# A change to a kernel

A Trainium2 kernel in Tile for eight cores. Each change is traced through the code before it is run; then its result is given, and at the end why.

## The inputs

From the reference program:

~~~python
D_MODEL = 2048
BATCH = 1
SEQ = 256
DEPTH = 1
H_A = 8
KV_A = 2
HPG_A = H_A // KV_A
HD_A = 128
L_CMP = 32
STRIDE_CMP = 16
L_SEL = 64
N_SEL = 8
WIN_A = 512
H_B = 8
KV_B = 2
HPG_B = H_B // KV_B
HD_B = 64
WIN_B = 128
H_C = 4
HD_C = 128
BLK_C = 256
TOPK_C = 3
Q_BLOCK = 128
GATHER_CHUNK = 64
N_GROUPS = 4
EXP_PER_GROUP = 8
N_EXPERTS = N_GROUPS * EXP_PER_GROUP
D_EXPERT = 256
TOPK_EXPERT = 2
LN_EPS = 1e-5
NEG_INF = -1e30
Q_A_W = H_A * HD_A
KV_A_W = 3 * 2 * KV_A * HD_A
GATE_A_W = 3 * H_A
Q_B_W = H_B * HD_B
KV_B_W = KV_B * HD_B
C_W = H_C * HD_C
MERGE_W = 3 * D_MODEL
IN_WIDTHS = (Q_A_W, KV_A_W, GATE_A_W, Q_B_W, KV_B_W, KV_B_W, C_W, C_W, C_W, MERGE_W)
D_IN = sum(IN_WIDTHS)
kernel_name = 'hybrid_nsa_swa_moba_hmoe'
~~~

The reference program's inputs, by name, type and shape, before any split over the cores:

~~~text
x: bfloat16 [1, 256, 2048]
w_in: bfloat16 [1, 2048, 11032]
nsa_cmp_pos: bfloat16 [1, 2, 32, 128]
nsa_cmp_w: bfloat16 [1, 2, 32, 128, 128]
sink_b: bfloat16 [1, 8]
w_br_a: bfloat16 [1, 1024, 2048]
w_br_b: bfloat16 [1, 512, 2048]
w_br_c: bfloat16 [1, 512, 2048]
w_out: bfloat16 [1, 2048, 2048]
ln1_g: bfloat16 [1, 2048]
ln1_b: bfloat16 [1, 2048]
w_group: bfloat16 [1, 2048, 4]
b_group: bfloat16 [1, 4]
w_router: bfloat16 [1, 2048, 32]
b_router: bfloat16 [1, 32]
w_gate: bfloat16 [1, 32, 2048, 256]
w_up: bfloat16 [1, 32, 2048, 256]
w_down: bfloat16 [1, 32, 256, 2048]
ln2_g: bfloat16 [1, 2048]
ln2_b: bfloat16 [1, 2048]
~~~

## The kernel

This version passes the check below. Parts that the changes do not touch are left out, as marked.

~~~python
import contextlib
import numpy as np
import ml_dtypes
from concourse import mybir
import concourse.bass as bass
BF = mybir.dt.bfloat16
F32 = mybir.dt.float32
ACT = mybir.ActivationFunctionType
ALU = mybir.AluOpType
AX = mybir.AxisListType
ds = bass.ds
CORES = ("core_a", "core_b", "hbm")
G8 = [list(range(8))]
ALPHA = 2.0 ** 0.25
EPS = 1e-5
NEG = -1e30
CAP = 64
WBUFS = 12
INF = 4
BIAS_W = 128 + 256 + 15 + 15 + 256 + 256
def input_shard_spec():
    return {
        "w_br_a": (None, None, CORES),
        "w_br_b": (None, None, CORES),
        "w_br_c": (None, None, CORES),
        "w_out": (None, CORES, None),
        "w_gate": (None, CORES, None, None),
        "w_up": (None, CORES, None, None),
        "w_down": (None, CORES, None, None),
    }
def _bias_table():
    out = np.zeros((8, 128, BIAS_W), np.float32)
    t0 = np.arange(128)[:, None]
    t1 = t0 + 128
    s = np.arange(256)[None, :]
    cpos = 16 * np.arange(15)[None, :] + 31
    for h in range(8):
        a = 2.0 ** -(h + 1)
        c = 2.0 ** (-2.0 * ((h // 2) + 1))
        tq = t0 + 128 * (h % 2)
        parts = [
# ... lines 42 to 48 left out
        out[h] = np.concatenate(parts, 1)
    return out.astype(ml_dtypes.bfloat16)
def _const_table():
    i = np.arange(128)
    r, c = i[:, None], i[None, :]
    return np.concatenate(
        [np.eye(128), np.tile(np.repeat(np.arange(CAP), 4)[None, :], (128, 1)), (r < c % 32) & (r < 32), (r < 32) & (c >= 0), r == c // 32], 1
    ).astype(np.float32).astype(ml_dtypes.bfloat16)
def _f32_table():
    i = np.arange(128)
    same = (i[:, None] % 32 == i[None, :] % 32) / 2048.0
    return np.concatenate([np.eye(128), same], 1).astype(np.float32)
def _index_table():
    out = np.zeros((8, 16), np.int32)
    out[:, 0] = [1536, 1792, 2048, 2304, 1024, 1280, 768, 3096]
    out[:, 1] = [2584, 2968, 0, 384, 3352, 3736, 4120, 4504]
    out[:, 2] = [2 + 16, 2 + 16, 2 + 16, 3 + 16, 3 + 16, 3 + 16, 12, 13]
    for pid in range(8):
        for r in range(8):
            m3 = 3 if pid in (2, 3) else 0
            out[pid, 3 + r] = ((pid + r // 2) & (3 - m3)) + (m3 & (r % 3))
    return out
def _scale_table():
    out = np.ones((8, 128, 8), np.float32)
    a, b = 128.0 ** -0.5, 0.125
    for core, scales in {6: {0: a, 1: a}, 0: {2: b, 3: b, 4: b}, 1: {2: b}, 2: {2: a, 3: a, 4: a}, 3: {2: a, 3: a, 4: a},
                         4: {2: a, 3: a, 4: a}, 5: {2: a}}.items():
        for j, v in scales.items():
            out[core, :, j] = v
    out[:, :, 5] = np.arange(128) >= 31
    return out
def kernel(tc, ins, outs):
    nc = tc.nc
    SYNC = mybir.DependencyInfo(mybir.DependencyClass.Sync, mybir.DependencyReason.DATA)
# ... lines 83 to 87 left out
    with contextlib.ExitStack() as es:
        wp = es.enter_context(tc.sbuf_pool(name="wp", bufs=WBUFS))
        one = es.enter_context(tc.sbuf_pool(name="one", bufs=1))
        psp = es.enter_context(tc.psum_pool(name="psp", bufs=8))
        def bank(name, shape, dt=F32):
            return psp.tile(shape, dt, name=name, tag="bank")
        def wtile(name, shape):
            return wp.tile(shape, BF, name=name, tag="w")
        stream = []
        tiny = []
        def wload(out, in_, inflight=3):
            if tiny:
                tload(*tiny.pop(0))
            d = nc.sync.dma_start(out=out, in_=in_)
            if len(stream) >= inflight:
                tc.add_manual_dep(d.ins, stream[-inflight].ins.name, SYNC, reason="pace")
            stream.append(d)
            return d
        def sload(out, in_):
            nc.scalar.dma_start(out=out, in_=in_)
        def tload(out, in_):
            nc.sync.dma_start(out=out, in_=in_)
        xn = one.tile([128, 2, 2048], BF, name="xn", tag="N")
        xv = ins["x"][0].rearrange("(c p) d -> p c d", p=128)
        cb = one.tile([128, 512 + 4 * CAP], BF, name="cb")
        sload(cb[:, 0:128], cb_d[:, 0:128])
        for c in range(2):
            for hb in range(2):
                sload(xn[:, c, hb * 1024:hb * 1024 + 1024], xv[:, c, hb * 1024:hb * 1024 + 1024])
        idb, iot = cb[:, 0:128], cb[:, 128:128 + 4 * CAP]
        tri, ones, selq = [cb[:, 128 + 4 * CAP + i * 128:256 + 4 * CAP + i * 128] for i in range(3)]
        sc = one.tile([128, 8], F32, name="sc")
        class Regs:
            def __init__(self, eng):
                self.pid = eng.partition_id()
                self.made = {}
            def __getattr__(self, k):
                if k not in self.made:
                    sa, pid = nc.s_assert_within, self.pid
                    self.made[k] = {
                        "grp": lambda: sa(pid >> 2, 0, 1),
                        "hlf": lambda: sa(pid >> 1, 0, 3),
                        "par": lambda: sa(pid & 1, 0, 1),
                        "six": lambda: sa((self.hlf + 1) >> 2, 0, 1),
                        "two": lambda: sa((self.hlf + 3) >> 2, 0, 1),
                        "mid": lambda: sa((self.hlf & 1) - self.six, 0, 1),
                        "third": lambda: sa((pid * 11) >> 5, 0, 2),
                    }[k]()
                return self.made[k]
        def late_sc():
            nc.scalar.dma_start(out=sc[:], in_=sc_d[ds(Regs(nc.scalar).pid, 1), :, :].rearrange("a p f -> p (a f)"))
        rok = sc[:, 5:6]
        def table(eng, pid_, col, lo, hi):
            return eng.value_load(tab_d[ds(pid_, 1), col:col + 1], min_val=lo, max_val=hi)
        rs = Regs(nc.sync)
        pid = rs.pid
# ... lines 144 to 150 left out
        for q in range(2):
            t = wtile(f"wib{q}", [128, 8, 384])
            for hf in range(2):
                kk = 8 * q + 4 * hf
                wload(t[:, 4 * hf:4 * hf + 4], wv[:, kk:kk + 4, ds(col_b, 384)], INF)
            wib.append(t)
        cw = one.tile([128, 2, 4, 128], BF, name="cw", tag="s4")
        for kv in range(2):
            wload(cw[:, kv], ins["nsa_cmp_w"][0, kv].rearrange("l d e -> d l e")[:, ds(pid * 4, 4), :], INF)
        cp8 = one.tile([8, 128], BF, name="cp8")
        for kv in range(2):
            tload(cp8[kv * 4:kv * 4 + 4, :], ins["nsa_cmp_pos"][0, kv][ds(pid * 4, 4), :])
        def wquarter(t, v, n=16):
            for q in range(0, n, 4):
                wload(t[:, q:q + 4], v[:, q:q + 4], INF)
        wmg = []
        def load_mg(i):
            t = wtile(f"wmg{i}", [128, 16, 256])
            for q in range(0, 16, 4):
                wload(t[:, q:q + 4], wv[:, q:q + 4, ds(4888 + i * 2048 + pid * 256, 256)], INF)
            wmg.append(t)
        load_mg(0)
        bias = one.tile([128, BIAS_W], BF, name="bias", tag="s6")
# ... lines 174 to 177 left out
        wga = one.tile([128, 16, 24], BF, name="wga")
        wload(wga[:], wv[:, :, 2560:2584], INF)
        snk = one.tile([128, 8], BF, name="snk")
        tload(snk[:], ins["sink_b"][0:1, :].partition_broadcast(128))
        tload(cb[:, 128:], cb_d[:, 128:])
        xo = one.tile([128, 512], BF, name="xo")
        lnr = one.tile([4, 4, 512], BF, name="lnr", tag="s7")
        rb = one.tile([128, 36], BF, name="rb")
        for q in range(4):
            tiny.append((xo[32 * q:32 * q + 32, :], ins["x"][0][ds(pid * 32, 32), q * 512:(q + 1) * 512]))
        for i, nm in enumerate(("ln1_g", "ln1_b", "ln2_g", "ln2_b")):
# ... lines 189 to 197 left out
        wbc = one.tile([128, 4, 256], BF, name="wbc")
# ... lines 199 to 201 left out
        for hf in range(4):
            wload(wo[:, hf // 2, hf % 2 * 1024:hf % 2 * 1024 + 1024], wov[:, hf // 2, hf % 2 * 1024:hf % 2 * 1024 + 1024], INF)
        cf = one.tile([128, 256], F32, name="cf")
        wload(cf[:], cf_d[:, :], INF)
        idf, blk = cf[:, 0:128], cf[:, 128:256]
        wrf = one.tile([128, 8, 2, 32], BF, name="wrf")
        wload(wrf[:], ins["w_router"][0].rearrange("(c p j) e -> p c j e", p=128, j=2), INF)
        wgf = one.tile([128, 8, 2, 4], BF, name="wgf")
        wload(wgf[:], ins["w_group"][0].rearrange("(c p j) e -> p c j e", p=128, j=2), INF)
        wg, wu, wd = [None] * 4, [None] * 4, [None] * 4
# ... lines 212 to 224 left out
        es.enter_context(tc.manual_schedule(engines={mybir.EngineType.PE, mybir.EngineType.Activation,
                                                     mybir.EngineType.DVE, mybir.EngineType.Pool}))
        wrm = one.tile([128, 512], BF, name="wrm", tag="th0")
        nc.vector.memset(wrm[:], 0.0)
        def warm(n, after=None):
            pw_ = bank("pwarm", [128, 512])
            for _ in range(n):
                nc.tensor.matmul(pw_[:], lhsT=wrm[:, 0:128], rhs=wrm[:], start=True, stop=True)
# ... lines 233 to 237 left out
        xT = one.tile([128, 16, 256], BF, name="xT", tag="X")
# ... lines 239 to 249 left out
        zs = one.tile([128, 6, 256], BF, name="zs", tag="s5")
        nc.gpsimd.memset(zs[:, 5:6], 0.0)
        zb = one.tile([128, 8, 256], BF, name="zb", tag="zb")
        om = one.tile([128, 640], BF, name="om")
        nc.gpsimd.memset(om[64:128, 384:640], 0.0)
        onef = one.tile([128, 128], F32, name="onef")
        nc.gpsimd.memset(onef[:], 1.0)
        mhalf = one.tile([128, 1], F32, name="mhalf")
        nc.gpsimd.memset(mhalf[:], -0.5)
        zr = one.tile([128, 24, 256], BF, name="zr", tag="Z")
        zra, zrb = zr[:, 0:16].rearrange("p (r a) t -> p r a t", a=2), zr[:, 16:24]
        cva = one.tile([128, 8, 62], F32, name="cva", tag="s8")
        tg = one.tile([128, 3, 2, 256], BF, name="tg")
        pgs = [None] * 3
        gate_work = [(i, m, q) for i in range(3) for m in range(2) for q in range(2)]
        def merge_gates(n):
            for _ in range(n):
                i, m, q = gate_work.pop(0)
                if q == 0:
                    pgs[i] = bank("pg", [128, 256])
                for k in range(8 * q, 8 * q + 8):
                    nc.tensor.matmul(pgs[i][:], lhsT=wmg[i][:, k, m * 128:(m + 1) * 128], rhs=xT[:, k, :],
                                     start=(k == 0), stop=(k == 15))
                if q == 1:
                    nc.scalar.activation(tg[:, i, m], pgs[i][:], ACT.Tanh, scale=0.5)
        def zdyn(b, t0=0, n=256):
            tt = slice(t0, t0 + n) if isinstance(t0, int) else ds(t0, n)
            return zr[:, ds(b, 1), tt].rearrange("p a t -> p (a t)")
        with tc.collective(replica_groups=G8, shared_outs=[zr[:], cva[:]], sems=3) as cc:
# ... lines 279 to 303 left out
            cpT = one.tile([128, 8], BF, name="cpT")
# ... lines 305 to 315 left out
            cvs = one.tile([128, 62], F32, name="cvs")
            nc.vector.tensor_copy(cvs[:], pcv[:].rearrange("p a b -> p (a b)"))
            inc3 = cc.remote_dma_broadcast_einops(cva[:], cvs[:], remote_sem=cc.sems[2], repeat="R p f -> S p R f")
            vn = one.tile([128, 4, 2, 128], BF, name="vn", tag="s3")
# ... lines 320 to 330 left out
            kbt = one.tile([64, 256], BF, name="kbt")
# ... lines 332 to 335 left out
        nmx = one.tile([128, 9], F32, name="nmx")
        sm = one.tile([128, 9], F32, name="sm")
        rr = one.tile([128, 9], F32, name="rr")
        widths = [15, 128, 128, 15, 256, 256, 128, 256, 256]
        pb = [one.tile([128, w], BF, name=f"pb{u}") for u, w in enumerate(widths)]
        def pu(u):
            return pb[u][:]
        def logits(ps, b, q, k):
            nc.tensor.matmul(ps, lhsT=idb, rhs=b, start=True, stop=False)
            nc.tensor.matmul(ps, lhsT=q, rhs=k, start=False, stop=True)
        def softmax(u, src):
            nc.scalar.activation(pu(u), src, ACT.Exp, bias=nmx[:, u:u + 1], accum_out=sm[:, u:u + 1])
        def finish(us, gate=None, step=1):
            sl = slice(us[0], us[-1] + 1, step)
            nc.vector.reciprocal(rr[:, sl], sm[:, sl])
            if gate is not None:
                nc.vector.tensor_tensor(rr[:, sl], rr[:, sl], gate, op=ALU.mult)
            for u in us:
                nc.vector.tensor_scalar(pu(u), pu(u), rr[:, u:u + 1], None, op0=ALU.mult)
        def negmax(sl, src):
            nc.vector.tensor_reduce(nmx[:, sl], src, axis=AX.X, op=ALU.max, negate=True)
        pT = one.tile([128, 11, 128], BF, name="pT", tag="s2")
        tu = [(4, 0), (4, 1), (5, 0), (5, 1), (1, 0), (2, 0), (8, 0), (8, 1), (6, 0), (7, 0), (7, 1)]
        idx = {ub: n for n, ub in enumerate(tu)}
        def transposes(lo, hi, eng):
            pt = bank("ptr", [128, hi - lo, 128], BF)
            for n in range(lo, hi):
                u, kk = tu[n]
                nc.tensor.transpose(pt[:, n - lo, :], pu(u)[:, kk * 128:(kk + 1) * 128], idb)
            eng(pT[:, lo:hi], pt[:])
        q0, q1 = zdyn(i_qa, 0, 128), zdyn(i_qa, 128, 128)
# ... lines 367 to 369 left out
        logits(s1[:, 1, :], b_n1, q1, k1)
        negmax(slice(4, 6), s1[:])
        s0 = bank("s0", [128, 2, 128])
        logits(s0[:, 0, :], b_n0, q0, zdyn(rt.grp, 0, 128))
        logits(s0[:, 1, :], b_n0, q0, zdyn(rt.grp + 4, 0, 128))
        nc.tensor.matmul(pqb[:, 0], lhsT=cb[:, ds(rt.par * 64, 64)], rhs=zdyn(rt.six + 16), start=True, stop=True)
        softmax(4, s1[:, 0, :])
        softmax(5, s1[:, 1, :])
        negmax(slice(1, 3), s0[:])
        softmax(1, s0[:, 0, :])
        softmax(2, s0[:, 1, :])
        cvr = one.tile([128, 2, 31], F32, name="cvr")
        nc.vector.tensor_reduce(cvr[:].rearrange("p a b -> p (a b)"), cva[:].rearrange("p r f -> p f r"), axis=AX.X, op=ALU.add)
        kvcT = one.tile([128, 2, 15], BF, name="kvcT")
        for kv in range(2):
            nc.vector.tensor_scalar(kvcT[:, kv, :], cvr[:, kv, ds(rv.grp * 15, 15)], cvr[:, kv, 30:31], None, op0=ALU.add)
        skf = one.tile([128, 2], F32, name="skf")
        nc.vector.tensor_scalar(skf[:, 0:1], snk[:, ds(rv.pid, 1)], 1.0, None, op0=ALU.mult)
        nc.vector.tensor_scalar(skf[:, 1:2], skf[:, 0:1], -1.0, None, op0=ALU.mult)
        pvc = bank("pvc", [15, 128], BF)
        nc.tensor.transpose(pvc[:], kvcT[:, 1, :], idb)
        vcn = one.tile([15, 128], BF, name="vcn")
        nc.scalar.copy(vcn[:], pvc[:])
        s4 = bank("s4", [128, 2, 16])
        logits(s4[:, 0, 0:15], b_c[0], q0, kvcT[:, 0, :])
        logits(s4[:, 1, 0:15], b_c[1], q1, kvcT[:, 0, :])
        negmax(slice(0, 4, 3), s4[:, :, 0:15])
        softmax(0, s4[:, 0, 0:15])
        softmax(3, s4[:, 1, 0:15])
        qb = one.tile([64, 256], BF, name="qb")
        nc.vector.tensor_copy(qb[:], pqb[:, 0])
        s3 = bank("s3", [128, 256])
        logits(s3[:], b_cc, zdyn(rt.six + 20, nc.s_assert_within(rt.par * 128, 0, 128), 128), zdyn(rt.grp + 21))
        s2 = bank("s2", [128, 384])
        logits(s2[:, 0:128], b_n0, qb[:, 0:128], kbt[:, 0:128])
# ... lines 405 to 410 left out
        ga = one.tile([128, 2, 24], F32, name="ga")
        nc.scalar.activation(ga[:], pga[:], ACT.Tanh, scale=0.5)
        gs = one.tile([128, 2, 3], F32, name="gs")
        nc.vector.tensor_scalar(gs[:], ga[:, :, ds(rv.pid * 3, 3)], 0.5, 0.5, op0=ALU.mult, op1=ALU.add)
        nc.vector.tensor_tensor(gs[:, 0, 0:1], gs[:, 0, 0:1], rok, op=ALU.mult)
        finish((4, 5), gs[:, 1, 1:3])
        for kk in range(2):
            nc.tensor.transpose(pvt[:, 2, kk, :], zdyn(rt.two + 22, kk * 128, 128), idb)
        negmax(slice(8, 9), s3[:])
        softmax(8, s3[:])
        finish((1, 2), gs[:, 0, 1:3])
        finish((0, 3), gs[:, :, 0], 3)
        merge_gates(1)
        negmax(slice(6, 7), s2[:, 0:128])
        negmax(slice(7, 8), s2[:, 128:384])
        nc.vector.tensor_scalar(nmx[:, 6:8], nmx[:, 6:8], skf[:, 1:2], None, op0=ALU.min)
        softmax(6, s2[:, 0:128])
        softmax(7, s2[:, 128:384])
        transposes(0, 6, nc.vector.tensor_copy)
        pt3 = bank("pt3", [15, 2, 128], BF)
        nc.tensor.transpose(pt3[:, 0, :], pu(0), idb)
        nc.tensor.transpose(pt3[:, 1, :], pu(3), idb)
        pcT = one.tile([15, 2, 128], BF, name="pcT")
        nc.vector.tensor_copy(pcT[:], pt3[:])
        esk = one.tile([128, 2], F32, name="esk")
# ... lines 436 to 438 left out
        for c in range(2):
# ... lines 440 to 444 left out
            for n, (l, r) in enumerate(mm):
                nc.tensor.matmul(po[:, c * 128:(c + 1) * 128], lhsT=l, rhs=r, start=(n == 0), stop=(n == len(mm) - 1))
        nc.vector.tensor_copy(om[:, 0:256], po[:])
        nc.vector.tensor_copy(vn[:, 2], pvt[:, 2])
        nc.vector.tensor_tensor(sm[:, 6:8], sm[:, 6:8], esk[:], op=ALU.add)
        finish((6, 7, 8))
        merge_gates(1)
        transposes(6, 11, nc.scalar.copy)
        oall = one.tile([128, 8, 640], BF, name="oall", tag="R1")
        with tc.collective(replica_groups=G8, shared_outs=[oall[:]], sems=2) as cc:
            inc2 = cc.remote_dma_broadcast_einops(oall[:, :, 0:256], om[:, 0:256], remote_sem=cc.sems[1], repeat="R p f -> S p R f")
            poc = bank("poc", [128, 128])
            for kk in range(2):
                nc.tensor.matmul(poc[:], lhsT=vn[:, 2, kk, :], rhs=pT[:, idx[(8, kk)], :], start=(kk == 0), stop=(kk == 1))
            nc.vector.tensor_copy(om[:, 256:384], poc[:])
            pob = bank("pob", [64, 256])
            nc.tensor.matmul(pob[:, 0:128], lhsT=vn[:, 3, 0, 0:64], rhs=pT[:, idx[(6, 0)], :], start=True, stop=True)
            for kk in range(2):
                nc.tensor.matmul(pob[:, 128:256], lhsT=vn[:, 3, kk, 0:64], rhs=pT[:, idx[(7, kk)], :], start=(kk == 0), stop=(kk == 1))
            nc.scalar.copy(om[0:64, 384:640], pob[:])
            inc = cc.remote_dma_broadcast_einops(oall[:, :, 256:640], om[:, 256:640], remote_sem=cc.sems[0], repeat="R p f -> S p R f")
            merge_gates(len(gate_work))
            lnq = one.tile([128, 4, 512], BF, name="lnq", tag="s8b")
            for i in range(4):
                pln = bank("pln", [128, 512])
                nc.tensor.matmul(pln[:], lhsT=selq[0:4, :], rhs=lnr[:, i], start=True, stop=True)
                nc.vector.tensor_copy(lnq[:, i], pln[:])
            pgb = bank("pgb", [128, 2, 4, 128], BF)
            for i in range(2):
                lv = lnq[:, i].rearrange("p (h f j) -> p h j f", h=2, j=2)
                for h in range(2):
                    for j in range(2):
                        nc.tensor.transpose(pgb[:, i, 2 * h + j, :], lv[:, h, j], idb)
            gbf = one.tile([128, 2, 4, 4], F32, name="gbf")
            nc.vector.tensor_copy(gbf[:].rearrange("p i q a -> p i a q"), pgb[:, :, :, 0:128:32])
            gw = one.tile([128, 16, 36], F32, name="gw")
            cpr = one.tile([128, 2, 36], F32, name="cpr")
            bw = one.tile([128, 16, 36], F32, name="bw", tag="s2")
            for i, t in ((0, gw), (1, bw)):
                gb_ = gbf[:, i].rearrange("p q a -> p (q a)").unsqueeze(2)
                nc.gpsimd.tensor_tensor(t[:, :, 0:4], wgf[:].rearrange("p c j e -> p (c j) e"), gb_.to_broadcast([128, 16, 4]), op=ALU.mult)
                nc.gpsimd.tensor_tensor(t[:, :, 4:36], wrf[:].rearrange("p c j e -> p (c j) e"), gb_.to_broadcast([128, 16, 32]), op=ALU.mult)
            xres = one.tile([128, 2, 256], F32, name="xres", tag="s1")
            nc.vector.tensor_scalar(xres[:].rearrange("p h f -> p (h f)"), xo[:], ALPHA, None, op0=ALU.mult)
            cc.wait_inc(cc.sems[1], inc2, acquire=[oall[:, :, 0:256]])
            cc.wait_inc(cc.sems[0], inc, acquire=[oall[:, :, 256:640]])
        mg = one.tile([128, 2, 256], BF, name="mg")
        for m in range(2):
            cs = slice(m * 128, (m + 1) * 128)
            mu = one.tile([128, 3, 256], F32, name=f"mu{m}", tag=("mu", "zb")[m])
            for br in (0, 1, 2):
                pbr = bank("pbr", [128, 256])
                if br == 0:
                    mm = [(wba[:, h, cs], oall[:, h, 0:256]) for h in range(8)]
                elif br == 1:
                    mm = [(wbb[:, h, cs], oall[0:64, h, 384:640]) for h in range(8)]
                else:
                    mm = [(wbc[:, j, cs], oall[:, 2 * j:2 * j + 2, 256:384]) for j in range(4)]
                for n, (l, r) in enumerate(mm):
                    nc.tensor.matmul(pbr[:], lhsT=l, rhs=r, start=(n == 0), stop=(n == len(mm) - 1))
                nc.vector.scalar_tensor_tensor(mu[:, br], tg[:, br, m], 1.0, pbr[:], op0=ALU.add, op1=ALU.mult)
                if br == 1:
                    nc.gpsimd.tensor_tensor(mu[:, 0], mu[:, 0], mu[:, 1], op=ALU.add)
            nc.vector.tensor_tensor(mg[:, m], mu[:, 0], mu[:, 2], op=ALU.add)
        def partial_half(nm, ysrc, h, lhs, rhs, early=False):
            pps_ = [bank(nm, [128, 2, 256]) for _ in range(4)]
            def mms(s2_, a, m):
                for q in range(4):
                    nc.tensor.matmul(pps_[s2_][32 * q:32 * q + 32, a], lhsT=lhs(m, 2 * s2_ + a), rhs=rhs(m, q, h),
                                     start=(m == 0), stop=(m == 1))
            if early:
                for s2_ in range(4):
                    mms(s2_, 0, 0)
            for s2_ in range(4):
                if not early:
                    mms(s2_, 0, 0)
                mms(s2_, 0, 1)
                mms(s2_, 1, 0)
                mms(s2_, 1, 1)
                if s2_ % 2:
                    nc.scalar.copy(ysrc[:, h, 2 * s2_:2 * s2_ + 2], pps_[s2_][:])
                else:
                    nc.vector.tensor_copy(ysrc[:, h, 2 * s2_:2 * s2_ + 2], pps_[s2_][:])
        def send_half(cc, ysrc, ydst, h):
            return cc.remote_dma_broadcast_einops(ydst[:, h], ysrc[:, h], remote_sem=cc.sems[h], rearrange="R p S f -> S p R f")
        sq = one.tile([128, 256], F32, name="sq")
        def sum_half(nm, ydst, h):
            pys = bank(nm + "s", [128, 256])
            for r in range(8):
                nc.tensor.matmul(pys[:], lhsT=idb, rhs=ydst[:, h, r], start=(r == 0), stop=(r == 7))
            return pys
        def moment_half(pst, st, h):
            nc.tensor.matmul(pst[:], lhsT=blk, rhs=st[:, h], start=(h == 0), stop=(h == 1))
        def moments(nm, pst):
            nmean = one.tile([128, 1], F32, name=nm + "nmean")
            nc.vector.tensor_scalar(nmean[:], pst[:, 0:1], -1.0, None, op0=ALU.mult)
            var = one.tile([128, 1], F32, name=nm + "var")
            nc.vector.scalar_tensor_tensor(var[:], nmean[:], pst[:, 0:1], pst[:, 1:2], op0=ALU.mult, op1=ALU.add)
            nc.vector.tensor_scalar(var[:], var[:], 0.0, EPS, op0=ALU.max, op1=ALU.add)
            rstd = one.tile([128, 1], F32, name=nm + "rstd")
            nc.gpsimd.tensor_tensor(rstd[:], var[:], mhalf[:], op=ALU.pow)
            return nmean[:], rstd
        y1 = one.tile([128, 2, 8, 256], BF, name="y1", tag="N")
        ya1 = one.tile([128, 2, 8, 256], BF, name="ya1", tag="R2")
        with tc.collective(replica_groups=G8, shared_outs=[ya1[:]], sems=2) as cc:
            incs = []
            for h in range(2):
                partial_half("pw", y1, h, lambda m, s_: mg[:, m, 32 * s_:32 * s_ + 32],
                             lambda m, q, h: wo[:, m, q * 512 + h * 256:q * 512 + h * 256 + 256], h == 0)
                incs.append(send_half(cc, y1, ya1, h))
            for i, t in ((0, gw), (1, bw)):
                nc.vector.tensor_reduce(cpr[:, i], t[:].rearrange("p c e -> p e c"), axis=AX.X, op=ALU.add)
            pcs = bank("pcs", [128, 72])
            nc.tensor.matmul(pcs[:], lhsT=onef[:], rhs=cpr[:].rearrange("p a b -> p (a b)"), start=True, stop=True)
            csum = one.tile([128, 36], F32, name="csum")
            nc.vector.tensor_scalar(csum[:], pcs[:, 0:36], 1.0 / 2048, None, op0=ALU.mult)
            crow = one.tile([128, 36], F32, name="crow")
            nc.vector.tensor_tensor(crow[:], pcs[:, 36:72], rb[:], op=ALU.add)
            for h in range(2):
                cc.wait_inc(cc.sems[h], incs[h], acquire=[ya1[:, h]])
        z1 = one.tile([128, 2, 256], F32, name="z1", tag="s3")
        zg = one.tile([128, 2, 256], F32, name="zg", tag="s5")
        zT = one.tile([128, 2, 2, 128], F32, name="zT", tag="s2")
        st1 = one.tile([128, 2, 2], F32, name="st1")
        plg = bank("plg", [128, 36])
        def z_half(h, pys):
            nc.vector.scalar_tensor_tensor(z1[:, h], pys[:], 0.5, xres[:, h], op0=ALU.mult, op1=ALU.add,
                                           accum_out=st1[:, h, 0:1])
            nc.scalar.activation(sq[:], z1[:, h], ACT.Square, accum_out=st1[:, h, 1:2])
            nc.gpsimd.tensor_tensor(zg[:, h], z1[:, h], lnq[:, 0, h * 256:(h + 1) * 256], op=ALU.mult)
        def zt_half(h):
            pzt = bank("pzt", [128, 2, 128])
            zv = z1[:, h].rearrange("p (f j) -> p j f", j=2)
            for j in range(2):
                nc.tensor.transpose(pzt[:, j, :], zv[:, j], idf)
            nc.vector.tensor_copy(zT[:, h], pzt[:])
        def logit_half(h):
            for j in range(2):
                for q in range(4):
                    nc.tensor.matmul(plg[32 * q:32 * q + 32, :], lhsT=zT[:, h, j, 32 * q:32 * q + 32], rhs=gw[:, 4 * q + 2 * h + j, :],
                                     start=(h == 0 and j == 0), stop=(h == 1 and j == 1))
# ... lines 586 to 596 left out
        slg = one.tile([128, 36], F32, name="slg")
        nc.scalar.copy(slg[:], plg[:])
        plt = bank("plt", [128, 36])
        nc.tensor.matmul(plt[:], lhsT=blk, rhs=slg[:], start=True, stop=True)
        def bc(ap, n):
            return ap.unsqueeze(len(ap.shape)).to_broadcast(list(ap.shape) + [n])
        def small(nm, w, dt=F32):
            return one.tile([128, w], dt, name=nm)
        x1b = one.tile([128, 2, 256], BF, name="x1b", tag="x1b")
        t1 = one.tile([128, 2, 256], F32, name="t1", tag="s4")
        xall = one.tile([128, 2, 8, 256], BF, name="xall", tag="R1")
        cwr = one.tile([128, 8, 32], BF, name="cwr")
        x1f = one.tile([128, 2, 256], F32, name="x1f", tag="s1")
        with tc.collective(replica_groups=G8, shared_outs=[xall[:], cwr[:]], sems=3) as cc:
            incs = []
            def centre(h, gain, zg_, t_, nm_):
                nc.vector.scalar_tensor_tensor(t_[:, h], gain[:, h * 256:h * 256 + 256], nm_, zg_[:, h], op0=ALU.mult, op1=ALU.add)
            for h in range(2):
                centre(h, lnq[:, 0], zg, t1, nmean)
            for h in range(2):
                nc.vector.scalar_tensor_tensor(x1b[:, h], t1[:, h], rstd[:], lnq[:, 1, h * 256:h * 256 + 256], op0=ALU.mult, op1=ALU.add)
                incs.append(cc.remote_dma_broadcast_einops(xall[:, h], x1b[:, h], remote_sem=cc.sems[h], repeat="R p f -> S p R f"))
            tl, lg = small("tl", 36), small("lg", 36)
            nc.vector.scalar_tensor_tensor(tl[:], csum[:], nmean, plt[:], op0=ALU.mult, op1=ALU.add)
            rs2k = small("rs2k", 1)
            nc.vector.tensor_scalar(rs2k[:], rstd[:], 2048.0, None, op0=ALU.mult)
            nc.vector.scalar_tensor_tensor(lg[:], tl[:], rs2k[:], crow[:], op0=ALU.mult, op1=ALU.add)
            ngm = small("ngm", 1)
            nc.vector.tensor_reduce(ngm[:], lg[:, 0:4], axis=AX.X, op=ALU.max, negate=True)
            eg, sge = small("eg", 4), small("sge", 1)
            nc.scalar.activation(eg[:], lg[:, 0:4], ACT.Exp, bias=ngm[:], accum_out=sge[:])
            pen, el = small("pen", 4), small("el", 32)
            nc.vector.tensor_scalar(pen[:], lg[:, 0:4], ngm[:], 0.0, op0=ALU.add, op1=ALU.is_lt)
            nc.vector.scalar_tensor_tensor(el[:].rearrange("p (g e) -> p g e", g=4), bc(pen[:], 8), NEG,
                                           lg[:, 4:36].rearrange("p (g e) -> p g e", g=4), op0=ALU.mult, op1=ALU.add)
            m8 = small("m8", 8)
            nc.vector.max(m8[:], el[:])
            dl, td, rg, w1, w2 = [small(n_, 1) for n_ in ("dl", "td", "rg", "w1", "w2")]
            nc.vector.tensor_tensor(dl[:], m8[:, 1:2], m8[:, 0:1], op=ALU.subtract)
            nc.scalar.activation(td[:], dl[:], ACT.Tanh, scale=0.5)
            nc.vector.reciprocal(rg[:], sge[:])
            nc.vector.tensor_scalar(rg[:], rg[:], 0.25, None, op0=ALU.mult)
            nc.vector.tensor_scalar(w2[:], td[:], rg[:], rg[:], op0=ALU.mult, op1=ALU.add)
            nc.vector.scalar_tensor_tensor(w1[:], rg[:], 2.0, w2[:], op0=ALU.mult, op1=ALU.subtract)
            c1, c2 = small("c1", 32), small("c2", 32)
            nc.vector.tensor_scalar(c2[:], el[:], m8[:, 1:2], w2[:], op0=ALU.is_equal, op1=ALU.mult)
            nc.vector.tensor_scalar(c1[:], el[:], m8[:, 0:1], w1[:], op0=ALU.is_equal, op1=ALU.mult)
            cwm = small("cwm", 32, BF)
            nc.vector.tensor_tensor(cwm[:], c1[:], c2[:], op=ALU.max)
            inc3 = cc.remote_dma_broadcast_einops(cwr[:], cwm[:], remote_sem=cc.sems[2], repeat="R p f -> S p R f")
            for h in range(2):
                nc.vector.scalar_tensor_tensor(x1f[:, h], t1[:, h], rstd[:], lnq[:, 1, h * 256:h * 256 + 256], op0=ALU.mult, op1=ALU.add)
            for h in range(2):
                cc.wait_inc(cc.sems[h], incs[h], acquire=[xall[:, h]])
            cc.wait_inc(cc.sems[2], inc3, acquire=[cwr[:]])
        warm(18)
        cw4 = one.tile([128, 8, 4], BF, name="cw4")
        nc.vector.tensor_copy(cw4[:], cwr[:, :, ds(rv.pid * 4, 4)])
        sel = one.tile([128, 8, 4], BF, name="sel")
        nc.vector.tensor_scalar(sel[:], cw4[:], 0.0, None, op0=ALU.is_gt)
        pps = bank("pps", [128, 8, 4])
        nc.tensor.matmul(pps[:], lhsT=tri, rhs=sel[:], start=True, stop=False)
        for s_ in range(7):
            nc.tensor.matmul(pps[:, s_ + 1:], lhsT=ones, rhs=sel[:, s_:s_ + 1].to_broadcast([128, 7 - s_, 4]), start=False, stop=(s_ == 6))
        pos = one.tile([128, 8, 4], F32, name="pos")
        nc.vector.tensor_scalar(pos[:], sel[:], -4096.0, 4096.0, op0=ALU.mult, op1=ALU.add)
        posb = one.tile([128, 8, 4], BF, name="posb")
        nc.vector.tensor_tensor(posb[:], pos[:], pps[:], op=ALU.add)
        gt = one.tile([128, 8, CAP, 4], BF, name="gt", tag="s7")
        iot4 = iot.rearrange("p (c e) -> p c e", e=4)
        for hf in range(2):
            ss = slice(4 * hf, 4 * hf + 4)
            nc.vector.tensor_tensor(gt[:, ss], iot4.unsqueeze(1).to_broadcast([128, 4, CAP, 4]),
                                    posb[:, ss].unsqueeze(2).to_broadcast([128, 4, CAP, 4]), op=ALU.is_equal)
        gwt = one.tile([32, 8, 4, CAP], BF, name="gwt", tag="zb")
        nc.gpsimd.tensor_tensor(gwt[:].rearrange("p s e c -> p s c e"), gt[0:32],
                                cw4[0:32].unsqueeze(2).to_broadcast([32, 8, CAP, 4]), op=ALU.mult)
        xg = one.tile([128, 16, 4 * CAP], BF, name="xg", tag="X")
        for h in range(2):
            pxg = [bank(f"pxg{q}", [128, 2, 4 * CAP]) for q in range(4)]
            for j in range(2):
                for s_ in range(8):
                    for q in range(4):
                        nc.tensor.matmul(pxg[q][:, j], lhsT=xall[32 * q:32 * q + 32, h, s_, j * 128:(j + 1) * 128],
                                         rhs=gt[32 * q:32 * q + 32, s_].rearrange("p c e -> p (c e)"), start=(s_ == 0), stop=(s_ == 7))
            for q in range(4):
                dst = xg[:, 4 * q + 2 * h:4 * q + 2 * h + 2].rearrange("p k (e c) -> p k e c", e=4)
                src = pxg[q][:].rearrange("p k (c e) -> p k e c", e=4)
                if q % 2:
                    nc.scalar.copy(dst, src)
                else:
                    nc.vector.tensor_copy(dst, src)
        yg = one.tile([128, 2, 2, 4, 256], BF, name="yg", tag="N")
        aT = [None] * 4
        korder = [4 * q + 2 * h + j for h in range(2) for q in range(4) for j in range(2)]
        def gate_up(e):
            ph = bank("ph", [128, 4, CAP])
            for fb in range(4):
                w = wg[e] if fb < 2 else wu[e]
                for n, k in enumerate(korder):
                    nc.tensor.matmul(ph[:, fb], lhsT=w[:, k, (fb % 2) * 128:(fb % 2 + 1) * 128],
                                     rhs=xg[:, k, e * CAP:(e + 1) * CAP], start=(n == 0), stop=(n == 15))
            th = one.tile([128, 2, CAP], F32, name=f"th{e}", tag=f"th{e % 2}")
            nc.scalar.activation(th[:], ph[:, 0:2], ACT.Tanh, scale=0.5)
            sg = one.tile([128, 2, CAP], F32, name=f"sg{e}", tag=f"sg{e % 2}")
            nc.vector.scalar_tensor_tensor(sg[:], th[:], 1.0, ph[:, 0:2], op0=ALU.add, op1=ALU.mult)
            aT[e] = one.tile([128, 2, CAP], BF, name=f"aT{e}")
            nc.vector.tensor_tensor(aT[e][:], sg[:], ph[:, 2:4], op=ALU.mult)
        def down(pr, h):
            for q2 in range(2):
                pd = bank("pd", [128, 2, 256])
                for a in range(2):
                    for f in range(2):
                        for i in range(2):
                            e = 2 * pr + i
                            nc.tensor.matmul(pd[64 * i:64 * i + 64, a], lhsT=aT[e][:, f, :], rhs=wd[e][:, f, 2 * q2 + a, h],
                                             start=(f == 0), stop=(f == 1))
                dst = yg[:, pr, h, 2 * q2:2 * q2 + 2]
                if q2 % 2:
                    nc.scalar.copy(dst, pd[:])
                else:
                    nc.vector.tensor_copy(dst, pd[:])
        gate_up(0)
        pgT = bank("pgT", [128, 2, 8, 32], BF)
        for pr in range(2):
            for s_ in range(8):
                nc.tensor.transpose(pgT[:, pr, s_, :], gwt[:, s_, 2 * pr:2 * pr + 2, :].rearrange("p e s -> p (e s)"), idb[0:32, 0:32])
        gT = one.tile([128, 2, 8, 32], BF, name="gT")
        nc.scalar.copy(gT[:], pgT[:])
        for e in range(1, 4):
            gate_up(e)
        y2 = one.tile([128, 2, 8, 256], BF, name="y2", tag="Z")
        ya2 = one.tile([128, 2, 8, 256], BF, name="ya2", tag="R2")
        def scatter(h):
            partial_half("pyc", y2, h, lambda pr, s_: gT[:, pr, s_, :], lambda pr, q, h: yg[:, pr, h, q])
        with tc.collective(replica_groups=G8, shared_outs=[ya2[:]], sems=2) as cc:
            down(0, 0)
            down(1, 0)
            down(0, 1)
            scatter(0)
            inc = send_half(cc, y2, ya2, 0)
            down(1, 1)
            scatter(1)
            inc2 = send_half(cc, y2, ya2, 1)
            cc.wait_inc(cc.sems[0], inc, acquire=[ya2[:, 0]])
            cc.wait_inc(cc.sems[1], inc2, acquire=[ya2[:, 1]])
        z2 = one.tile([128, 2, 256], F32, name="z2", tag="s3")
        z2g = one.tile([128, 2, 256], F32, name="z2g", tag="s5")
        st2 = one.tile([128, 2, 2], F32, name="st2")
        for h in range(2):
            pys = sum_half("l2", ya2, h)
            nc.vector.scalar_tensor_tensor(z2[:, h], x1f[:, h], ALPHA, pys[:], op0=ALU.mult, op1=ALU.add, accum_out=st2[:, h, 0:1])
            nc.scalar.activation(sq[:], z2[:, h], ACT.Square, accum_out=st2[:, h, 1:2])
            nc.gpsimd.tensor_tensor(z2g[:, h], z2[:, h], lnq[:, 2, h * 256:(h + 1) * 256], op=ALU.mult)
            if h == 0:
                pst2 = bank("l2p", [128, 2])
            moment_half(pst2, st2, h)
        nmean2, rstd2 = moments("l2", pst2)
        ob = one.tile([128, 2, 256], BF, name="ob", tag="x1b")
        t2 = one.tile([128, 2, 256], F32, name="t2", tag="s4")
        oa = one.tile([128, 2, 8, 256], BF, name="oa", tag="R1")
        with tc.collective(replica_groups=G8, shared_outs=[oa[:]], sems=2) as cc:
            incs = []
            for h in range(2):
                centre(h, lnq[:, 2], z2g, t2, nmean2)
            for h in range(2):
                nc.vector.scalar_tensor_tensor(ob[:, h], t2[:, h], rstd2[:], lnq[:, 3, h * 256:h * 256 + 256], op0=ALU.mult, op1=ALU.add)
                incs.append(cc.remote_dma_broadcast_einops(oa[:, h], ob[:, h], remote_sem=cc.sems[h], repeat="R p f -> S p R f"))
            for h in range(2):
                cc.wait_inc(cc.sems[h], incs[h], acquire=[oa[:, h]])
        for h in range(2):
            for q in range(4):
                eng = nc.sync if q % 2 == 0 else nc.scalar
                c0 = q * 512 + h * 256
                eng.dma_start(out=outs[0][0][:, c0:c0 + 256].rearrange("(s t) f -> t s f", s=8), in_=oa[32 * q:32 * q + 32, h])
~~~

## The check

Each version is built for the chip and then run in the instruction-level simulator with its race detector on. The run must end, and the outputs must be finite and agree with the reference within bounds. A version can fail by a data race, a semaphore race, a deadlock, NaN or inf, wrong values, a read of memory that it has not written, or a refusal by the build. The simulator fills memory that was never written with NaN and refuses most reads of bytes that still belong to an earlier tile. Tile gives a tile its slot at its first write; tiles of one tag take their slots in the order in which the code first writes them, while other ready work may be reordered; a deadlock over slots is found when the kernel is built.

## Change 1, to the kernel above

~~~diff
--- before.py
+++ after.py
@@ -17,6 +17,7 @@
 CAP = 64
 WBUFS = 12
 INF = 4
+ENGS = [mybir.EngineType.PE, mybir.EngineType.Activation, mybir.EngineType.DVE, mybir.EngineType.Pool]
 BIAS_W = 128 + 256 + 15 + 15 + 256 + 256
 def input_shard_spec():
     return {
@@ -506,7 +507,7 @@
                 if br == 1:
                     nc.gpsimd.tensor_tensor(mu[:, 0], mu[:, 0], mu[:, 1], op=ALU.add)
             nc.vector.tensor_tensor(mg[:, m], mu[:, 0], mu[:, 2], op=ALU.add)
-        def partial_half(nm, ysrc, h, lhs, rhs, early=False):
+        def partial_half(nm, ysrc, h, lhs, rhs, early=False, add=False):
             pps_ = [bank(nm, [128, 2, 256]) for _ in range(4)]
             def mms(s2_, a, m):
                 for q in range(4):
@@ -521,10 +522,13 @@
                 mms(s2_, 0, 1)
                 mms(s2_, 1, 0)
                 mms(s2_, 1, 1)
-                if s2_ % 2:
-                    nc.scalar.copy(ysrc[:, h, 2 * s2_:2 * s2_ + 2], pps_[s2_][:])
+                dst = ysrc[:, h, 2 * s2_:2 * s2_ + 2]
+                if add:
+                    nc.vector.tensor_tensor(dst, dst, pps_[s2_][:], op=ALU.add)
+                elif s2_ % 2:
+                    nc.scalar.copy(dst, pps_[s2_][:])
                 else:
-                    nc.vector.tensor_copy(ysrc[:, h, 2 * s2_:2 * s2_ + 2], pps_[s2_][:])
+                    nc.vector.tensor_copy(dst, pps_[s2_][:])
         def send_half(cc, ysrc, ydst, h):
             return cc.remote_dma_broadcast_einops(ydst[:, h], ysrc[:, h], remote_sem=cc.sems[h], rearrange="R p S f -> S p R f")
         sq = one.tile([128, 256], F32, name="sq")
@@ -662,34 +666,47 @@
         nc.vector.tensor_scalar(pos[:], sel[:], -4096.0, 4096.0, op0=ALU.mult, op1=ALU.add)
         posb = one.tile([128, 8, 4], BF, name="posb")
         nc.vector.tensor_tensor(posb[:], pos[:], pps[:], op=ALU.add)
-        gt = one.tile([128, 8, CAP, 4], BF, name="gt", tag="s7")
         iot4 = iot.rearrange("p (c e) -> p c e", e=4)
-        for hf in range(2):
-            ss = slice(4 * hf, 4 * hf + 4)
-            nc.vector.tensor_tensor(gt[:, ss], iot4.unsqueeze(1).to_broadcast([128, 4, CAP, 4]),
-                                    posb[:, ss].unsqueeze(2).to_broadcast([128, 4, CAP, 4]), op=ALU.is_equal)
-        gwt = one.tile([32, 8, 4, CAP], BF, name="gwt", tag="zb")
-        nc.gpsimd.tensor_tensor(gwt[:].rearrange("p s e c -> p s c e"), gt[0:32],
-                                cw4[0:32].unsqueeze(2).to_broadcast([32, 8, CAP, 4]), op=ALU.mult)
-        xg = one.tile([128, 16, 4 * CAP], BF, name="xg", tag="X")
-        for h in range(2):
-            pxg = [bank(f"pxg{q}", [128, 2, 4 * CAP]) for q in range(4)]
-            for j in range(2):
-                for s_ in range(8):
-                    for q in range(4):
-                        nc.tensor.matmul(pxg[q][:, j], lhsT=xall[32 * q:32 * q + 32, h, s_, j * 128:(j + 1) * 128],
-                                         rhs=gt[32 * q:32 * q + 32, s_].rearrange("p c e -> p (c e)"), start=(s_ == 0), stop=(s_ == 7))
-            for q in range(4):
-                dst = xg[:, 4 * q + 2 * h:4 * q + 2 * h + 2].rearrange("p k (e c) -> p k e c", e=4)
-                src = pxg[q][:].rearrange("p k (c e) -> p k e c", e=4)
-                if q % 2:
-                    nc.scalar.copy(dst, src)
-                else:
-                    nc.vector.tensor_copy(dst, src)
+        def slots(posb_):
+            gt = one.tile([128, 8, CAP, 4], BF, name="gt", tag="s7")
+            for hf in range(2):
+                ss = slice(4 * hf, 4 * hf + 4)
+                nc.vector.tensor_tensor(gt[:, ss], iot4.unsqueeze(1).to_broadcast([128, 4, CAP, 4]),
+                                        posb_[:, ss].unsqueeze(2).to_broadcast([128, 4, CAP, 4]), op=ALU.is_equal)
+            gwt = one.tile([32, 8, 4, CAP], BF, name="gwt", tag="zb")
+            nc.gpsimd.tensor_tensor(gwt[:].rearrange("p s e c -> p s c e"), gt[0:32],
+                                    cw4[0:32].unsqueeze(2).to_broadcast([32, 8, CAP, 4]), op=ALU.mult)
+            return gt, gwt
+        def gather(gt):
+            xg = one.tile([128, 16, 4 * CAP], BF, name="xg", tag="X")
+            for h in range(2):
+                pxg = [bank(f"pxg{q}", [128, 2, 4 * CAP]) for q in range(4)]
+                for j in range(2):
+                    for s_ in range(8):
+                        for q in range(4):
+                            nc.tensor.matmul(pxg[q][:, j], lhsT=xall[32 * q:32 * q + 32, h, s_, j * 128:(j + 1) * 128],
+                                             rhs=gt[32 * q:32 * q + 32, s_].rearrange("p c e -> p (c e)"), start=(s_ == 0), stop=(s_ == 7))
+                for q in range(4):
+                    dst = xg[:, 4 * q + 2 * h:4 * q + 2 * h + 2].rearrange("p k (e c) -> p k e c", e=4)
+                    src = pxg[q][:].rearrange("p k (c e) -> p k e c", e=4)
+                    if q % 2:
+                        nc.scalar.copy(dst, src)
+                    else:
+                        nc.vector.tensor_copy(dst, src)
+            return xg
+        gt, gwt = slots(posb)
+        pct = bank("pct", [128, 4])
+        for s_ in range(8):
+            nc.tensor.matmul(pct[:], lhsT=ones, rhs=sel[:, s_], start=(s_ == 0), stop=(s_ == 7))
+        most = one.tile([128, 1], F32, name="most")
+        nc.vector.tensor_reduce(most[:], pct[:], axis=AX.X, op=ALU.max)
+        mosti = one.tile([128, 1], mybir.dt.int32, name="mosti")
+        nc.vector.tensor_copy(mosti[:], most[:])
+        xg = gather(gt)
         yg = one.tile([128, 2, 2, 4, 256], BF, name="yg", tag="N")
         aT = [None] * 4
         korder = [4 * q + 2 * h + j for h in range(2) for q in range(4) for j in range(2)]
-        def gate_up(e):
+        def gate_up(e, xg):
             ph = bank("ph", [128, 4, CAP])
             for fb in range(4):
                 w = wg[e] if fb < 2 else wu[e]
@@ -700,9 +717,10 @@
             nc.scalar.activation(th[:], ph[:, 0:2], ACT.Tanh, scale=0.5)
             sg = one.tile([128, 2, CAP], F32, name=f"sg{e}", tag=f"sg{e % 2}")
             nc.vector.scalar_tensor_tensor(sg[:], th[:], 1.0, ph[:, 0:2], op0=ALU.add, op1=ALU.mult)
-            aT[e] = one.tile([128, 2, CAP], BF, name=f"aT{e}")
-            nc.vector.tensor_tensor(aT[e][:], sg[:], ph[:, 2:4], op=ALU.mult)
-        def down(pr, h):
+            a_ = one.tile([128, 2, CAP], BF, name=f"aT{e}")
+            nc.vector.tensor_tensor(a_[:], sg[:], ph[:, 2:4], op=ALU.mult)
+            return a_
+        def down(pr, h, aT, dst):
             for q2 in range(2):
                 pd = bank("pd", [128, 2, 256])
                 for a in range(2):
@@ -711,32 +729,50 @@
                             e = 2 * pr + i
                             nc.tensor.matmul(pd[64 * i:64 * i + 64, a], lhsT=aT[e][:, f, :], rhs=wd[e][:, f, 2 * q2 + a, h],
                                              start=(f == 0), stop=(f == 1))
-                dst = yg[:, pr, h, 2 * q2:2 * q2 + 2]
                 if q2 % 2:
-                    nc.scalar.copy(dst, pd[:])
+                    nc.scalar.copy(dst[:, 2 * q2:2 * q2 + 2], pd[:])
                 else:
-                    nc.vector.tensor_copy(dst, pd[:])
-        gate_up(0)
-        pgT = bank("pgT", [128, 2, 8, 32], BF)
-        for pr in range(2):
-            for s_ in range(8):
-                nc.tensor.transpose(pgT[:, pr, s_, :], gwt[:, s_, 2 * pr:2 * pr + 2, :].rearrange("p e s -> p (e s)"), idb[0:32, 0:32])
-        gT = one.tile([128, 2, 8, 32], BF, name="gT")
-        nc.scalar.copy(gT[:], pgT[:])
+                    nc.vector.tensor_copy(dst[:, 2 * q2:2 * q2 + 2], pd[:])
+        def slots_t(gwt, tag=None):
+            pgT = bank("pgT", [128, 2, 8, 32], BF)
+            for pr in range(2):
+                for s_ in range(8):
+                    nc.tensor.transpose(pgT[:, pr, s_, :], gwt[:, s_, 2 * pr:2 * pr + 2, :].rearrange("p e s -> p (e s)"), idb[0:32, 0:32])
+            gT = one.tile([128, 2, 8, 32], BF, name="gT", tag=tag or "gT")
+            nc.scalar.copy(gT[:], pgT[:])
+            return gT
+        aT[0] = gate_up(0, xg)
+        gT = slots_t(gwt)
         for e in range(1, 4):
-            gate_up(e)
+            aT[e] = gate_up(e, xg)
         y2 = one.tile([128, 2, 8, 256], BF, name="y2", tag="Z")
         ya2 = one.tile([128, 2, 8, 256], BF, name="ya2", tag="R2")
         def scatter(h):
             partial_half("pyc", y2, h, lambda pr, s_: gT[:, pr, s_, :], lambda pr, q, h: yg[:, pr, h, q])
+        def overflow(h):
+            with tc.If(nmost > CAP):
+                for p in range(1, 256 // CAP):
+                    posx = one.tile([128, 8, 4], BF, name="posx", tag="posx")
+                    nc.vector.tensor_scalar(posx[:], posb[:], -float(CAP * p), None, op0=ALU.add)
+                    gt_, gwt_ = slots(posx)
+                    xg_ = gather(gt_)
+                    gT_ = slots_t(gwt_, "s5")
+                    a_ = [gate_up(e, xg_) for e in range(4)]
+                    yx = [one.tile([128, 4, 256], BF, name=f"yx{pr}", tag=("s3", "s4")[pr]) for pr in range(2)]
+                    for pr in range(2):
+                        down(pr, h, a_, yx[pr])
+                    partial_half("pyx", y2, h, lambda pr, s_: gT_[:, pr, s_, :], lambda pr, q, h: yx[pr][:, q], add=True)
         with tc.collective(replica_groups=G8, shared_outs=[ya2[:]], sems=2) as cc:
-            down(0, 0)
-            down(1, 0)
-            down(0, 1)
+            down(0, 0, aT, yg[:, 0, 0])
+            down(1, 0, aT, yg[:, 1, 0])
+            down(0, 1, aT, yg[:, 0, 1])
             scatter(0)
+            nmost = nc.values_load(mosti[0:1, 0:1], engines=ENGS, min_val=0, max_val=256)
+            overflow(0)
             inc = send_half(cc, y2, ya2, 0)
-            down(1, 1)
+            down(1, 1, aT, yg[:, 1, 1])
             scatter(1)
+            overflow(1)
             inc2 = send_half(cc, y2, ya2, 1)
             cc.wait_inc(cc.sems[0], inc, acquire=[ya2[:, 0]])
             cc.wait_inc(cc.sems[1], inc2, acquire=[ya2[:, 1]])
~~~

### Trace

1. Hunks in order.
 - `ENGS`: a list of four engines.
 - `partial_half`: gains `add`, which does `tensor_tensor(dst, dst, pps_[s2_][:], op=ALU.add)` on the four banks.
 - The gather code becomes `slots` (tags s7, zb) and `gather` (tag X, four banks per half).
 - New `pct` bank [128, 4], `most`, `mosti`.
 - `gate_up(e, xg)`: returns a tile named `aT{e}`; also tags th0/th1, sg0/sg1.
 - `down` takes `aT` and `dst`; `slots_t` takes a tag.
 - `overflow(h)`: a `tc.If` with three passes, tags posx, s7, zb, X, s5, s3, s4 and the names `aT0`..`aT3`.
 - The last collective: calls `values_load`, `overflow(0)` and `overflow(1)`.

2. `partial_half` with `add`. The shape of `dst` is `ysrc[:, h, 2*s2_:2*s2_+2]` = [128, 2, 256], equal to the bank tile. VectorE takes one PSUM input and one SBUF input, and the Trainium skill's PSUM page allows at most one tensor from PSUM, so this is legal. The add reads `y2[:, h]`, which the preceding `scatter(h)` wrote with `add=False`. All four slices (s2_ 0 to 3) are written there, so nothing is unwritten.

3. Count path. `pct` sums eight matmuls with `lhsT=ones`, `rhs=sel[:, s_]` of shape [128, 4]; start at s_=0, stop at 7. `ones` is (r < 32), so it counts each token once over 8 × 32 = 256. `most` is at most 256, within `max_val=256`. `mosti` is an int32 written by `tensor_copy` before `values_load` reads `mosti[0:1, 0:1]`. The engines that run the `If` body are TensorE (matmul, transpose), ScalarE, VectorE and GpSimd (`gwt`); `ENGS` names all four and the body issues no DMA. The internals of `values_load` are not printed.

4. `posx` arithmetic. For p=1 the offset is -64, for p=2 it is -128, for p=3 it is -192. A selected token at position 64 gets 0 in pass 1, and position 255 gets 63 in pass 3. Integers up to 255 are exact in bf16. An unselected token has `posb` near 4096; minus 192 it is still far above 63 and matches no slot. The arithmetic closes.

5. Do the shared tags s7, zb and X have their earlier tiles finished?
 - `gt` (s7) is last read by the first `gather` and by `gwt`.
 - `gwt` (zb) is last read by `slots_t(gwt)`, before the collective.
 - `xg` (X) is last read by `gate_up(3, xg)`, also before it.
 All last readers stand ahead of `overflow(0)` in code, so each slot can be released.

6. Tags s3, s4, s5. `z1` (s3) is read in the first layer norm; `t1` (s4) is last read for `x1f`; `zg` (s5) by `centre`. All precede the `If`. `yx0`, `yx1` take 4 × 256 × 2 = 2048 bytes, the size of `z1` and `t1` (2 × 256 × 4). `gT_` takes 2 × 8 × 32 × 2 = 1024 bytes in s5, smaller than `zs` at 3072. The original `gT` is still read by `scatter(1)` after `overflow(0)`, yet `slots_t(gwt_, "s5")` puts the second one in another slot, so `gT` survives.

7. `yg`: `down` in `overflow` writes `yx[pr]`, not `yg`. `yg[:, 0, 1]`, which is written ahead of the `If` and read after it, is untouched.

8. `aT`: does a second tile of the same tag appear while the first has readers left? `gate_up` creates `a_ = one.tile([128, 2, CAP], BF, name=f"aT{e}")` without a tag, in pool `one` with `bufs=1`. By which key are the slots shared? In the passing code nine `pb{u}` tiles come from one comprehension without a tag and are all live together, as are the four `aT{e}` from one statement. With `bufs=1` that needs the given name as the tag. So tag `aT2` has one slot and tag `aT3` one slot.

9. The order of calls in the collective:
 - `down(0, 0, ...)` reads aT[0], aT[1].
 - `down(1, 0, ...)` reads e = 2*1+0 = 2 and 3.
 - `down(0, 1, ...)` reads aT[0], aT[1] for the last time.
 - `scatter(0)`, then `overflow(0)`: `a_ = [gate_up(e, xg_) for e in range(4)]`.
 - After it, `down(1, 1, aT, yg[:, 1, 1])` reads aT[2], aT[3] again.
 In pass p=1 the new `aT0` and `aT1` find their old tiles finished. The new `aT2` is first written by `nc.vector.tensor_tensor(a_[:], sg[:], ph[:, 2:4], op=ALU.mult)`. Its slot is released only after every reader of the old aT[2], including the `down(1, 1, ...)` matmuls that stand after the `If`.

10. Can those matmuls move ahead? TensorE is in `tc.manual_schedule(engines={...PE...})`, so its order is the written one, and the code inside an `If` is scheduled as a unit that outside work cannot enter. The later matmuls on TensorE come after the `overflow(0)` block. Within it, pass 1's `down(pr, h, a_, yx[pr])` for pr=1 reads the new aT2, which needs VectorE's write, which needs the release, which needs matmuls queued behind the block. That is a closed cycle. It does not depend on whether any expert exceeds 64 tokens, since slots are assigned when the kernel is built.

11. Remaining places. `overflow(1)` reuses `aT{e}` after `overflow(0)`'s own last readers and after `down(1, 1)`; it would have no such cycle. PSUM: eight slots, `gather` asks four at a time and `partial_half` four, each evacuated by instructions that follow; no cycle there. `send_half(cc, y2, ya2, 0)` follows `overflow(0)`, which writes only h=0, while `overflow(1)` writes only h=1 before its send; no overlap with the sends in flight. `xall` (R1) is read in both blocks and `oa` takes R1 later, so it remains intact. New space is `most`, `mosti`, `posx`: small.

12. Weighing. The expected first failure is the slot cycle on `aT2` (then `aT3`), certain on every schedule and found while building. The less certain points are the unseen rules of `values_load` and of an `If` inside a collective; nothing printed shows them refusing. Forecast: a deadlock over the single slots of tags `aT2` and `aT3`.

Verdict before the run: it deadlocks (chance of passing: 5 in 100).

### Result

The version deadlocked.

~~~text
concourse.bass_interp.DeadlockException: Deadlock detected!
Tile aT2_2287 (needed by I-1904, BassTileConditionalBlock from kernel.py::753) is waiting for a slot of tag 'aT2' (without tag= or offset=, a tile's tag is its name) of pool 'one' (bufs=1); all of that tag's slots are held by aT2_1682.
If the tiles on a line above must be live at the same time, raise bufs= for their tag or give some of them another tag.
Core 0, ins I-3612, InstRemoteDMABroadcastHostgenTriggerAnt from kernel.py::533 deadlocked waiting for instruction I-3577, InstTensorTensor from kernel.py::527 to complete in instruction I-3612
Core 0, ins I-3612, InstRemoteDMABroadcastHostgenTriggerAnt from kernel.py::533 deadlocked waiting for instruction I-3611, InstTensorTensor from kernel.py::527 to complete in instruction I-3612
Core 0, ins I-3612, InstRemoteDMABroadcastHostgenTriggerAnt from kernel.py::533 deadlocked waiting for instruction I-1904, BassTileConditionalBlock from kernel.py::753 to start in instruction I-3612
Core 0, ins I-3614, InstMatmult from kernel.py::730 deadlocked waiting for instruction I-1904, BassTileConditionalBlock from kernel.py::753 to start in instruction I-3614
Core 0, ins I-3614, InstMatmult from kernel.py::730 deadlocked waiting for instruction I-3595, InstMatmult from kernel.py::514 to start in instruction I-3614
Core 0, ins I-3615, InstMatmult from kernel.py::730 deadlocked waiting for instruction I-3595, InstMatmult from kernel.py::514 to start in instruction I-3615
Core 0, ins I-3615, InstMatmult from kernel.py::730 deadlocked waiting for instruction I-3614, InstMatmult from kernel.py::730 to start in
~~~

## Trying a fix

Steps 9 and 10 found it: aT2_1682 holds the only slot that aT2_2287, inside block I-1904 (line 753), needs, and matmul I-3614 (line 730) waits for that block. The last readers `down(1, 1, ...)` must precede `overflow(0)`; moving them also frees `aT3` and takes no space.

~~~diff
--- before.py
+++ after.py
@@ -768,8 +768,8 @@
             down(0, 1, aT, yg[:, 0, 1])
             scatter(0)
+            down(1, 1, aT, yg[:, 1, 1])
             nmost = nc.values_load(mosti[0:1, 0:1], engines=ENGS, min_val=0, max_val=256)
             overflow(0)
             inc = send_half(cc, y2, ya2, 0)
-            down(1, 1, aT, yg[:, 1, 1])
             scatter(1)
             overflow(1)
~~~

Every reader of the four original `aT{e}` tiles now stands before the first block, so both single slots come free without it. `yg[:, 1, 1]` stays intact until `scatter(1)`, and no tile or byte is added. The deadlock may have hidden a second fault: slot reuse over the three passes inside the `If`, or the lowering of `values_load` and the `If` within a collective. Those unseen rules are the main risk; passing is more likely than not. Chance of passing: 72 in 100.

The patched version passed the check.

The run confirms that the slot cycle is gone and that no second fault stops the check; the patched version was not run on a chip, and the result does not say whether an expert exceeded 64 tokens, so whether the bodies ran is not shown. The patch cures the fault. "must precede" is too strong: a separate slot would also do. Given up is the overlap of `down(1, 1, ...)` with the first send.

## Why change 1 failed

Without `tag=` or `offset=`, a tile's tag is its name, as the message states; in pool `one` (`bufs=1`) two such tiles of one name cannot be live together. An `If` is scheduled as one unit, so a slot that its body needs cannot wait for a reader that `tc.manual_schedule` keeps behind it. Before the change each `aT{e}` was made once and nothing asked for its slot again, so late readers did no harm.

On a chip. The build stops while the instructions are being ordered, so no program exists and nothing reaches a chip.

The trace in hindsight. Steps 8 to 10 decided it. The message confirms the tag rule, inferred in step 8 from the passing tiles, and the unit scheduling of the `If`.

Step 10 routes the wait through VectorE's write inside pass 1; the message shows the whole block waiting to start. The cycle is the same.

Step 12's `aT3` is sound by the code; the message lists only `aT2`.

Recounted and correct: 2048 bytes for `yx`, 1024 for `gT_`, 3072 for `zs`, offsets 64, 128, 192. Step 1 misnames one place: the collective over `ya2`, which holds `values_load` and both `overflow` calls, is followed by the one over `oa`. The forecast does not rest on that.

The doubts whether `values_load` and an `If` inside a collective are refused are settled by the patched version, which keeps both and passes.

To carry over. When a helper that allocates a named tile without `tag=` or `offset=` is called again inside a conditional block, take its tag from its name and check that with `bufs=1` no reader of the first tile is queued behind the block.
